# A change to a kernel

A Trainium2 kernel in raw Bass. Each change is traced through the code before it is run; then its result is given, and at the end why.

## The inputs

From the reference program:

~~~python
D_MODEL = 1024
BATCH = 1
SEQ = 256
DEPTH = 1
HEAD_DIM = 64
N_HEADS_DIL = 8
N_HEADS_MOBA = 8
N_HEADS_SELF = N_HEADS_DIL + N_HEADS_MOBA
DIL_WIDTH = N_HEADS_DIL * HEAD_DIM
MOBA_WIDTH = N_HEADS_MOBA * HEAD_DIM
MIX_WIDTH = DIL_WIDTH + MOBA_WIDTH
DILATION_PAIRS = ((128, 1), (512, 4), (2048, 16))
MOBA_BLOCK = 256
MOBA_TOPK = 3
MOBA_QCHUNK = 16
N_BUCKETS = 32
MAX_DISTANCE = 2048
N_MEM = 256
N_HEADS_MEM = 4
HEAD_DIM_MEM = D_MODEL // N_HEADS_MEM
D_FF = 2816
CONV_WIDTH = 3
EPS = 1e-6
NEG_INF = -1e30
DEPTH_2 = 2
GRID_W = 64
CTX_LEN = 256
N_Q_HEADS = 8
N_KV_HEADS = 2
GQA_GROUP = N_Q_HEADS // N_KV_HEADS
HEAD_DIM_2 = 128
ATTN_WIDTH = N_Q_HEADS * HEAD_DIM_2
KV_WIDTH = N_KV_HEADS * HEAD_DIM_2
ROPE_THETA = 10000.0
ROPE_FREQS = HEAD_DIM_2 // 4
Q_BLOCK = 128
ATTN_SCALE = 1.0 / math.sqrt(HEAD_DIM_2)
GMLP_WIDTH = D_MODEL
GMLP_GROUPS = 4
GMLP_GROUP_DIM = GMLP_WIDTH // GMLP_GROUPS
CHUNK = 128
CONV_WIDTH_2 = D_MODEL
CONV_KERNEL = 31
N_BRANCHES = 3
def setup_inputs(seed=0):
    out = dict(first_inputs(seed))
    for name, value in second_inputs(seed + 1).items():
        if name != "x":
            out[name + "_2"] = value
    return out
def setup_inputs(seed=0):
    import zlib
    import numpy as np
    out = dict(_drawn_inputs(seed))
    spreads = {}
    factors = {'g_out_dil': 4.975,
     'g_out_moba': 4.935,
     'g_cross': 8.0,
     'g_mem': 8.0,
     'g_ffn': 4.575,
     'conv_b': 6.783,
     'ctx_2': 2.95,
     'q_norm_g_2': 8.0,
     'k_norm_g_2': 8.0,
     'conv_b_2': 7.782,
     'conv_norm_b_2': 8.0}
    for name, (base, spread) in spreads.items():
        noise = np.random.default_rng([zlib.crc32(name.encode()), seed]).standard_normal(out[name].shape)
        drawn = base * np.exp(spread * noise) if base else spread * noise
        out[name] = __import__('jax').numpy.asarray(drawn.astype(out[name].dtype))
    for name, factor in factors.items():
        out[name] = (out[name] * factor).astype(out[name].dtype)
    return out
~~~

## The kernel

This version passes the check below. Parts that the changes do not touch are left out, as marked.

~~~python
import math
from contextlib import ExitStack
import numpy as np
import concourse.bass as bass
from concourse import mybir
F32 = mybir.dt.float32
F32R = mybir.dt.float32r
I32 = mybir.dt.int32
ALU = mybir.AluOpType
ACT = mybir.ActivationFunctionType
AX = mybir.AxisListType
P = 128
S = 256
D = 1024
KT = D // P
NQ = 4
NW = 512
# ... lines 18 to 25 left out
GRID_W, ROPE_THETA = 64, 10000.0
HD2, QH, KVH = 128, 8, 2
Q_OFF, K_OFF = 0, 1024
GU_OFF, GV_OFF, CG_OFF, GATE_OFF = 1536, 2560, 3584, 5632
TAPS2, PAD2 = 31, 15
GELU_A, GELU_B = 0.7978845608028654, 0.044715
LAYERS = 2
class Step:
    def __init__(self, kind, after=None, **args):
        self.kind, self.after = kind, after or {}
        self.of = args.get("of")
        self.l, self.s, self.h, self.g = args.get("l"), args.get("s"), args.get("h"), args.get("g")
        self.c, self.j, self.half = args.get("c"), args.get("j"), args.get("half")
        self.res, self.xn, self.src, self.dst = args.get("res"), args.get("xn"), args.get("src"), args.get("dst")
        self.slot, self.own, self.out = args.get("slot"), args.get("own"), args.get("out")
        self.scale, self.shift, self.imm, self.banks = (args.get(k) for k in ("scale", "shift", "imm", "banks"))
        self.ready, self.wait, self.tab, self.tk = (args.get(k) for k in ("ready", "wait", "tab", "tk"))
        self.rq, self.rk, self.gv, self.gu = (args.get(k) for k in ("rq", "rk", "gv", "gu"))
# ... lines 44 to 49 stand in the diff
def toeplitz_constants():
    d = np.arange(384) - (P - 1)
    n = np.maximum(d, 0)
    exact = N_BUCKETS // 2
# ... lines 54 to 63 left out
def rope_constants():
    freqs = HD2 // 4
    row = np.repeat(np.arange(S // GRID_W), GRID_W).astype(np.float32)
    col = np.tile(np.arange(GRID_W), S // GRID_W).astype(np.float32)
# ... lines 68 to 71 left out
def make_plan():
    jobs = []
    def job(evac, w, n0, typ, slot, k0=0, nk=KT, n=NW, ready=None, **args):
        units = [[0, 1], [2, 3], [4, 5], [6, 7]] if nk == 8 else [[0, 1], [2, 3], [4], [5]]
        jb = Step("job", evac=evac, w=w, n0=n0, typ=typ, slot=slot, k0=k0, nk=nk, cols=n, units=units,
                             ready=ready or {}, aux=[[], [], [], []], **args)
        jobs.append(jb)
        return jb
    def put(jb, q, kind, **args):
        p = Step(kind, **args)
        jb.aux[q].append(p)
        return p
# ... lines 84 to 87 left out
    def transposed(jb, q, src, slot, ready, scale=None, shift=None, imm=1.0, banks=(0, 1, 2, 3)):
        return put(jb, q, "T", src=src, slot=slot, scale=scale, shift=shift, imm=imm, banks=banks,
                   after={"pe": ready})
    ada = [dict(l=l, c=c) for l in range(LAYERS) for c in range(6 * D // NW)]
    n_ada = [0]
    def ada_job():
        a = ada[n_ada[0]]
        n_ada[0] += 1
        return job("ada", f"ada{a['l']}", a["c"] * NW, "C", None, l=a["l"], c=a["c"], ready={0: [("pp_c4", None, 0, 1)]})
# ... lines 97 to 103 stand in the diff
    put(j_qa, 1, "pp_c")
# ... lines 105 to 111 stand in the diff
    j_va.after = {"act": [("pp_cols2", None, 0, 1)]}
    j_qb = job("cp", "w_in", 1536, "W", 0, ready=u, dst=("RA", 0))
    j_qb.after = {"act": [("t_pe", t_m, 4, 4)]}
    j_kb = job("cp", "w_in", 2048, "W", 0, ready=u, dst=("RA", 1))
    j_vb = job("cp", "w_in", 2560, "A", 0, ready=u, dst=("Yc", 1))
    a3 = ada_job()
    um = quarters(t_m)
    j_km0 = job("cp", "w_kv", 0, "W", 1, ready=um, dst=("TT", 0))
# ... lines 120 to 126 stand in the diff
    last = None
    for g in range(8):
        h = hosts[g]
# ... lines 130 to 133 left out
    put(j_km1, 1, "ynS", half=0)
    put(j_vm0, 1, "ynM", half=0)
    put(j_vm1, 1, "ynL", slot=2, half=0)
    put(j_vm1, 3, "ynS", half=1)
    put(a5, 0, "ynM", half=1)
    put(a5, 2, "ynL", slot=2, half=1)
    y_ready = {0: [("yn_lo", None, 0, 1)], 2: [("yn_lo", None, 0, 2)]}
    j_o0 = job("res", "w_out", 0, "A", 2, ready=y_ready, res="x")
    ada_job()
    j_o1 = job("res", "w_out", 512, "A", 2, res="x")
# ... lines 144 to 150 stand in the diff
    mh = [ada_job() for _ in range(5)]
    mas = []
    for h in range(HEADS_MEM):
        m = put(mh[h], 0, "ma", h=h, slot=1, ready=[("cp_done", j_q1, 1, 1)])
        put(mh[h], 3, "maT", of=m)
        put(mh[h + 1], 1, "maV", of=m)
        mas.append(m)
    j_mo0 = job("res", "w_o", 0, "A", 1, ready={q: [("ma_lo", mas[q], 1, 1)] for q in range(4)}, res="x")
    j_mo1 = job("res", "w_o", 512, "A", 1, res="x")
    put(mh[4], 3, "ctx_load", after={"pool": [("ma_pv", mas[3], 1, 1)]})
    t_f = cross_norm(32, ada_job(), j_mo1)
    def gate_up(c):
        n = min(NW, FF1 - c * NW)
        slot = 1 + (c // 2) % 2
# ... lines 165 to 168 left out
    def down(k, ups, nk):
        r = {0: [("up_lo", ups[0], 1, 1)], 2: [("up_lo", ups[1], 1, 1)]}
        jbs = []
        for n in range(2):
            jbs.append(job("res", "w_down", n * NW, "A", 1 + k % 2, k0=k * KT, nk=nk, ready=r, res="x"))
            ada_job()
        return jbs
    def mods(jb, jt, l, s):
        m = put(jb, 0, "modfin", l=l, s=s)
        put(jt, 0, "modT", of=m)
# ... lines 179 to 181 left out
    d0 = down(0, ups[0:2], 8)
    ups += [gate_up(c) for c in range(4, 6)]
    d1 = down(1, ups[2:4], 8)
# ... lines 185 to 191 stand in the diff
    CONV_PE_AT = [(name, q) for name in ("gate2", "gate3", "branch2") for q in range(3)]
    def mixer(l, s, t_h, slots, tab=None, kvc=None):
        w = f"win{l}"
        own = 2 if s == "x" else 0
        h_, a_, b_ = slots
# ... lines 197 to 200 left out
        ga0 = add("ga0", "glu_a", w, CG_OFF, "W", h_, half=0, ready=quarters(t_h))
        gg0 = add("gg0", "glu_g", w, CG_OFF + D, "W", h_, half=0, of=ga0)
# ... lines 203 to 205 left out
        ga1 = add("ga1", "glu_a", w, CG_OFF + NW, "W", h_, half=1)
        gg1 = add("gg1", "glu_g", w, CG_OFF + D + NW, "W", h_, half=1, of=ga1)
        gv = [add(f"gv{c}", "gelu", w, GV_OFF + c * NW, "A", h_, dst=("RA", c)) for c in range(2)]
        gu = [add(f"gu{c}", "gelu", w, GU_OFF + c * NW, "A", h_, dst=("RB", c)) for c in range(2)]
        gates, branches = [], []
# ... lines 211 to 220 left out
        if kvc:
            rkc = put(ga0, 0, "rk", of=kvc, s="c", tab=tab)
            tkc = put(ga0, 3, "tk", of=rkc, own=0)
            ga0.after = {"act": [("tk_pe", tkc, 1, 1)]}
# ... lines 225 to 228 left out
        put(gv[0], 0, "gb", src=("gmlp_g", l))
        if (l, s) != (0, "x"):
            put(kv, 2, "wsT", l=l)
        kv.after = {"act": [("gl_o", gg0, 1, 1)]}
        rk = put(q0, 0, "rk", of=kv, s=s, tab=tab)
        q0.after = {"act": [("rk_done", rk, 1, 1)]}
# ... lines 235 to 241 stand in the diff
        hosts = [ga1, gg1, gv[0], gv[1], gu[0], gu[1], gates[0], gates[1], ba[0]]
        at, tq = [], [tq0]
        for h in range(QH + 1):
# ... lines 245 to 248 left out
            if h < QH:
                p = put(hosts[h], 0 if h else 2, "at", h=h, s=s, own=own, l=l, slot=a_, tk=tk, rq=tq[h // 4])
# ... lines 251 to 255 left out
            if h < QH:
# ... lines 257 to 259 left out
                    put(hosts[h], 3, "atS", of=p)
                at.append(p)
            if h == 2:
                tq.append(put(gv[0], 3, "tq", of=rq1, banks=(0, 1)))
# ... lines 264 to 272 stand in the diff
        bg[0].ready = bg[1].ready = quarters(t_g)
        gates[0].after = {"act": [("gl_o", gg1, 1, 1)]}
        cv0 = [put(kv, 0, "conv0", half=0, l=l, job=gg0), put(gv[1], 2, "conv0", half=1, l=l, job=gg1)]
        pe_taps = range(TAPS2 - len(CONV_PE_AT), TAPS2)
        ops = [(half, tap) for half in range(2) for tap in range(1, TAPS2) if half == 0 or tap not in pe_taps]
# ... lines 278 to 282 left out
        for name, n in zip(CONV_NAMES, CONV_AT[s]):
            for q in range(NQ):
                for half, tap in ops[n * q // NQ:n * (q + 1) // NQ]:
                    put(J[name], q, "conv", half=half, l=l, of=cv0[half], taps=[tap])
            ops = ops[n:]
# ... lines 288 to 294 stand in the diff
        wo[0].ready = {q: [lo_of(t1 if q < 2 else t2, q + 1)] for q in range(NQ)}
        wo[0].after = {"dve": [("ln_lo", lo[1], 1, 1)]}
# ... lines 297 to 302 stand in the diff
        i_, o1, o2 = slots
        f1, f2 = [], []
        def up2(c):
            f1.append(f10 if f10 and c == 0 else job("relu2", f"ff1{l}", c * NW, "W", i_, c=c, out=(o1, o2)[(c // 2) % 2], ready=quarters(t)))
        def dn(k):
            rr = {0: [("r2_lo", f1[2 * k], 1, 1)], 2: [("r2_lo", f1[2 * k + 1], 1, 1)]}
            for n in range(2):
                f2.append(job("acc0" if k == 0 else "accy" if k == 3 else "acc", f"ff2{l}", n * NW, "A", (o1, o2)[k % 2], k0=k * KT, ready=rr, j=n))
                f2[-1].first_of, f2[-1].before = f2[n], f2[max(0, len(f2) - 3)]
# ... lines 312 to 325 left out
    fin = Step("final", after={"act": [("res_done", d2[1], 1, 1)], "dve": [("res_done", d2[1], 1, 1)]})
    J["ga0"].aux[2].insert(0, fin)
    t = ffn(0, "c", ada_job(), wo[1], 0)
    f1, f2 = mlp_jobs(0, "c", t, (0, 1, 2))
    t_next = prenorm(f2[4], 0, f2[5], 0, 0, "x", 0, "RA", 0, [("fin_x", None, 0, 1)])
    last_f2 = f2[-1]
    J, wo = mixer(0, "x", t_next, (0, 1, 2))
    po_c = Step("po", res="c", wait=last_f2)
    J["ga0"].aux[0].insert(0, po_c)
    t = ffn(0, "x", ada_job(), wo[1], 0)
    f1, f2 = mlp_jobs(0, "x", t, (0, 1, 2))
    mods(f1[4], f1[5], 1, "c")
    mods(f2[2], f2[3], 1, "x")
    t_c1 = prenorm(f2[4], 0, f2[5], 0, 1, "c", 0, "RA", 0, po=po_c)
# ... lines 340 to 345 stand in the diff
    t = ffn(1, "x", f10, wo[1], 1, (0, 0, 0))
    f1, f2 = mlp_jobs(1, "x", t, (1, 0, 2), f10)
    tail = [Step("po", res="x", wait=f2[-1])]
    count = {}
    frees = dict(cp="cp_done", q="q_cp", kv="kv_cp", res="res_done", gelu="ge_out", glu_a="gl_a", glu_g="gl_th",
# ... lines 351 to 353 left out
    def number(x, kind):
        x.n = count.get(kind, 0)
        count[kind] = x.n + 1
    def use(p, banks, after):
        p.bank_free = {b: bank[b] for b in banks if b in bank}
        for b in banks:
            bank[b] = after
    gb_reader, gb_count, conv_ops = None, 0, 0
    for jb in jobs + [None]:
# ... lines 363 to 442 left out
    for i, jb in enumerate(jobs):
        jb.i = i
        jb.two_back = jobs[i - 2] if i >= 2 else None
# ... lines 446 to 458 left out
def value(e):
    name, x, per, i = e
    return i if x is None else x.n * per + i
def build(nc, A, out):
    jobs, tail = make_plan()
    with ExitStack() as ctx:
        def sb(name, shape, dt=F32):
            return ctx.enter_context(nc.sbuf_tensor(name, shape, dt))
        sem = {n: ctx.enter_context(nc.semaphore(n)) for n in SEMS}
# ... lines 468 to 478 left out
        RA, RB = sb("RA", [P, 2 * D]), sb("RB", [P, 2 * D])
# ... lines 480 to 487 left out
        ident, ones = sb("ident", [P, P]), sb("ones", [P, P])
        C1, C2, CW = sb("C1", [P, P]), sb("C2", [P, 88]), sb("CW", [P, LAYERS, TAPS2 * KT])
# ... lines 490 to 497 left out
        st = sb("st", [P, 16, 16])
# ... lines 499 to 501 left out
        aps = ctx.enter_context(nc.psum_tensor("aps", [P, 4, NW], F32))
        mod_dram = nc.dram_tensor("mod_dram", [LAYERS, 4, 6 * D], F32)
        grow_dram = nc.dram_tensor("grow_dram", [LAYERS, 2, 2, D], F32)
        toep_dram = nc.dram_tensor("toep_dram", [HEADS1, 384], F32)
        flat = {"RA": RA, "RB": RB, "qT": qT, "Yc": Yc, "xres": res["x"], "cres": res["c"]}
        def rows(t):
            return t[:, :].rearrange("p (m d) -> p m d", m=2)
# ... lines 509 to 517 left out
        def column(spec, kt):
# ... lines 519 to 522 left out
            _, l, s, which = spec
# ... lines 524 to 527 left out
        def wait(eng, *events):
            for e in events:
                eng.wait_ge(sem[e[0]], value(e))
        def ev(name, x, per=1, i=1):
            return (name, x, per, i)
# ... lines 533 to 542 left out
        def t_step(p, b):
            if len(p.banks) == 4:
                return 1
            return 1 if b in (0, 3) else 3
        block = ctx.enter_context(nc.Block())
        @block.sync
        def _(sp):
            def load(dst, src, name):
                sp.dma_start(dst, src).then_inc(sem[name], 16)
# ... lines 552 to 562 left out
            sp.dma_start(out[0].rearrange("(m p) d -> p m d", p=P), rows(res["x"])).then_inc(sem["out_st"], 16)
            sp.wait_ge(sem["out_st"], 16)
        @block.gpsimd
        def _(pool):
            def load(dst, src, name):
                pool.dma_start(dst, src).then_inc(sem[name], 16)
            pool.memset(ident[:], 0.0).then_inc(sem["ident_ready"], 1)
# ... lines 570 to 600 left out
            def bias_load(g):
                src = bass.AP(tensor=toep_dram, offset=g * 4 * 384, ap=[[1, P], [384, 4], [1, S]])
# ... lines 603 to 608 left out
            def ctx_load(p):
                wait(pool, *p.after["pool"])
# ... lines 611 to 629 left out
            def gb(p):
                if p.free:
                    wait(pool, p.free)
                if p.src[0] == "g_final":
                    src = A["g_final"]
                elif p.src[0] == "gmlp_g":
                    src = A["gmlp_norm_g"][p.src[1]]
                else:
                    _, l, s, k = p.src
                    src = grow_dram.ap()[l, 1 if s == "c" else 0, k]
# ... lines 640 to 652 left out
            stages = dict(wsT=ws_load, toep=toep, ba=ba, ctx_load=ctx_load, modfin=modfin, modT=mod_t, gb=gb, tab=tab)
# ... lines 654 to 662 left out
        def _(pe):
# ... lines 664 to 667 left out
            def pp_c(p):
                free(p)
                pe.wait_ge(sem["c_in"], 32)
                nc.tensor.transpose(aps[:, 3, 0:16], PR[0:16, 6, :], ident[0:16, 0:16]).then_inc(sem["pp_pc"], 1)
            def pp(p):
# ... lines 673 to 675 left out
                nc.tensor.transpose(aps[:, 0, 0:P], PR[:, 0, :], ident[:]).then_inc(sem["pp_pe"], 1)
            def pp2(p):
                free(p)
                pe.wait_ge(sem["pr_in2"], 16 * 16)
                nc.tensor.transpose(aps[:, 0, 0:88], PR[0:88, 1, :], ident[0:88, 0:88])
                for i in range(4):
                    t = nc.tensor.transpose(aps[:, 1 + i // 2, 124 * (i % 2):124 * (i % 2) + 124], PR[0:124, 2 + i, :],
                                            ident[0:124, 0:124])
                t.then_inc(sem["pp_pe2"], 1)
            def toep(p):
                free(p)
# ... lines 687 to 702 stand in the diff
                q_, k_ = (qT[:, 0:4 * S], qT[:, 4 * S:8 * S]) if p.g < 4 else (RA[:, 0:4 * S], RA[:, 4 * S:8 * S])
                c = (p.g % 4) * S
                for hh in range(2):
                    r = slice(HD1 * hh, HD1 * hh + HD1)
# ... lines 707 to 709 left out
            def baT(p):
                free(p)
                for hh in range(2):
                    wait(pe, ev("ba_pn", p.of, 2, hh + 1))
                    for k in range(3):
                        t = nc.tensor.transpose(aps[:, 2 + hh, k * P:(k + 1) * P], Pb[:, hh, k * P:(k + 1) * P], ident[:])
# ... lines 716 to 727 left out
            def yn_sum(p):
                pe.wait_ge(sem["ones_ready"], 1)
                pe.wait_ge(sem["yn_sq"], p.half + 1)
# ... lines 731 to 760 left out
            def mod_t(p):
                free(p)
                wait(pe, ev("mf_sum", p.of))
                nc.tensor.transpose(aps[:, 3, 0:48], MF[:, 0, :], ident[0:48, 0:48]).then_inc(sem["mf_pe"], 1)
            def tq(p):
# ... lines 766 to 783 left out
            def at(p):
                wait(pe, ev("tk_cp", p.tk), ev("tq_cp", p.rq))
                kv = p.h // (QH // KVH)
                for m in range(2):
                    wait(pe, p.bank_free[m])
# ... lines 789 to 815 left out
            def spatial(p):
                wait(pe, ev("gn_done", p.of))
                g_ = rows(RA)
                for g in range(4):
                    wait(pe, p.bank_free[g])
# ... lines 821 to 845 left out
            def ln_var(p):
                free(p)
                wait(pe, ev("ln_sq", p.of))
                ln_sum(p, RB, 3).then_inc(sem["ln_vs"], 1)
            stages = dict(pp_c=pp_c, pp=pp, pp2=pp2, toep=toep, T=T, ba=ba, baT=baT, baV=baV, ynM=yn_sum, ma=ma, maT=maT, maV=maV,
# ... lines 851 to 888 left out
        def _(act):
            A_ = nc.scalar.activation
            steps = [0]
            def link(ins):
                steps[0] += 1
                ins.then_inc(sem["act_step"], 1)
                act.wait_ge(sem["act_step"], steps[0])
            def squares(src, junk, line, name):
                for m in range(2):
                    A_(junk[:, m, :], src[:, m, :], ACT.Square, accum_out=st[:, line, m:m + 1]).then_inc(sem[name], 1)
            def pn_stat(p):
                wait(act, *p.after["act"])
                x, junk = rows(res[p.res]), rows(flat[p.xn])
                for m in range(2):
                    if p.po:
                        wait(act, ev("po_x", p.po, 2, m + 1))
                    A_(junk[:, m, :], x[:, m, :], ACT.Square, accum_out=st[:, p.n % 2, m:m + 1]).then_inc(sem["pn_ss"], 1)
            def final(p):
                wait(act, *p.after["act"])
                squares(rows(res["x"]), rows(RB), 4, "fin_ss")
            def T(p):
                if p.scale:
                    wait(act, ("pp_cols", None, 0, 1) if p.scale[0] == "C1" else ("mf_c", None, 0, MODS[p.scale[1:3]] + 1))
                for b in p.banks:
                    wait(act, ev("t_pe", p, 4, b + 1))
                    if p.scale:
                        for i in range(2):
                            k = 2 * b + i
                            t = A_(ohi[:, p.slot, k, :], aps[:, b, i * S:(i + 1) * S], ACT.Identity,
                                   scale=column(p.scale, k), bias=column(p.shift, k) if p.shift else 0.0)
                    else:
                        t = A_(ohi[:, p.slot, 2 * b:2 * b + 2, :], tiles(bank(b), 2), ACT.Copy, scale=p.imm)
                    t.then_inc(sem["t_hi"], t_step(p, b))
            def pp_c(p):
                act.wait_ge(sem["pp_pc"], 1)
                A_(csb[:, 0, :], aps[:, 3, 0:16], ACT.Tanh, scale=0.5).then_inc(sem["pp_th"], 1)
            def ba(p):
                d0 = 16 + (p.n % 2) * 16
                for hh in range(2):
                    wait(act, ev("ba_nm", p, 2, hh + 1))
                    for m in range(2):
                        x = Pb[:, hh, 0:P] if m == 0 else Pb[:, hh, P:3 * P]
                        t = A_(x, x, ACT.Exp, bias=den[:, d0 + 2 * hh + m:d0 + 2 * hh + m + 1],
                               accum_out=den[:, d0 + 4 + 2 * hh + m:d0 + 5 + 2 * hh + m])
# ... lines 933 to 939 left out
            def baV(p):
                wait(act, ev("ba_pv", p.of))
                A_(RB[:, p.of.g * S:(p.of.g + 1) * S], aps[:, 0, 0:S], ACT.Copy).then_inc(sem["ba_y"], 1)
            def yn_squares(p):
                y = RB[:, p.half * 4 * S:(p.half + 1) * 4 * S]
                act.wait_ge(sem["ba_y"], 4 * (p.half + 1))
# ... lines 946 to 949 left out
                A_(AB[:], y, ACT.Square).then_inc(sem["yn_sq"], 1)
            def yn_hi(p):
                y = RB[:, p.half * 4 * S:(p.half + 1) * 4 * S]
                act.wait_ge(sem["yn_y"], p.half + 1)
                A_(ohi[:, p.slot, 4 * p.half:4 * p.half + 4, :], tiles(y, 4), ACT.Copy).then_inc(sem["yn_hi"], 1)
# ... lines 955 to 968 left out
            def maV(p):
                wait(act, ev("ma_pv", p.of))
                A_(ohi[:, p.of.slot, 2 * p.of.h:2 * p.of.h + 2, :], tiles(bank(2), 2), ACT.Copy).then_inc(sem["ma_hi"], 1)
# ... lines 972 to 974 left out
            def tq(p):
# ... lines 976 to 982 left out
            def atE(p):
# ... lines 984 to 989 left out
                for m in range(2):
                    u = (p.h // 4) * 8 + m * 4 + p.h % 4
                    A_(Pb[:, m, 0:nk], aps[:, m, 0:nk], ACT.Exp, scale=st[:, 3, u:u + 1],
                       bias=den[:, d0 + 2 + m:d0 + 3 + m], accum_out=den[:, d0 + 4 + m:d0 + 5 + m]).then_inc(sem["at_p"], 1)
            def atS(p):
# ... lines 995 to 998 left out
                for m in range(2):
                    t = A_(Pb[:, m, 0:nk], Pb[:, m, 0:nk], ACT.Identity, scale=den[:, d0 + 6 + m:d0 + 7 + m], bias=0.0)
# ... lines 1001 to 1005 left out
                    act.wait_ge(sem["at_pv"], p.n)
                A_(PTb[:, 0:nk], aps[:, 2:4, :].rearrange("p a b -> p (a b)")[:, 0:nk], ACT.Copy).then_inc(sem["at_pt"], 1)
            def atH(p):
# ... lines 1009 to 1016 stand in the diff
                    t = A_(Yc[:, k * S:(k + 1) * S], GLP[:, k, 0:S], ACT.Identity, scale=CW[:, p.l, k:k + 1],
                           bias=C2[:, 44 * p.l + 32 + k:44 * p.l + 33 + k])
                t.then_inc(sem["cv_first"], 1)
            def diag(p):
# ... lines 1021 to 1023 left out
                for i in range(4):
                    t = A_(Pb[:, p.n % 2, i * P:(i + 1) * P], ident[:], ACT.Copy,
                           scale=CW[:, p.l, p.tap * KT + 4 + i:p.tap * KT + 5 + i])
                t.then_inc(sem["dg_ready"], 1)
            def ln_mu(p):
                wait(act, ev("ln_d", p), p.rb_free)
                A_(RB[:], Yc[:], ACT.Square).then_inc(sem["ln_sq"], 1)
            def ln_out(p):
                wait(act, ev("ln_n", p.of))
                half = slice(p.half * 4 * S, (p.half + 1) * 4 * S)
# ... lines 1034 to 1038 left out
                A_(RB[:, half], Yc[:, half], ACT.Tanh, scale=0.5).then_inc(sem["ln_th"], 1)
                wait(act, ev("ln_r", p))
                A_(ohi[:, p.slot, 4 * p.half:4 * p.half + 4, :], tiles(RB[:, half], 4), ACT.Copy,
                   scale=0.5).then_inc(sem["ln_hi"], 1)
            stages = dict(pn_stat=pn_stat, final=final, T=T, pp_c=pp_c, ba=ba, baT=baT, baV=baV, ynS=yn_squares, ynL=yn_hi, ma=ma,
                          maT=maT, maV=maV, wsT=wsT_, tq=tq, tk=tk, atE=atE, atS=atS, atT=atT, atH=atH, gv_sq=gv_sq,
                          conv0=conv0, diag=diag, ln_mu=ln_mu, ln_out=ln_out)
            LATE = ("conv0", "diag")
# ... lines 1047 to 1055 left out
            def q_rows(jb, g):
                A_(rows(RA)[:, :, jb.c * NW:(jb.c + 1) * NW], tiles(g, 2), ACT.Copy)
                A_(TT[:, 0, :], g, ACT.Square).then_inc(sem["q_cp"], 1)
            def kv_rows(jb, g):
# ... lines 1060 to 1062 left out
                A_(tiles(AB[:, 2 * S:4 * S], 2), gt[:, :, 0:S], ACT.Square).then_inc(sem["kv_cp"], 1)
            def gelu(jb, g):
                link(A_(TT[:, 0, :], g, ACT.Square))
                A_(TT[:, 0, :], TT[:, 0, :], ACT.Copy, scale=GELU_A * GELU_B, bias=GELU_A).then_inc(sem["ge_sq"], 1)
            def gelu_tanh(jb, g):
                wait(act, ev("ge_z", jb))
                A_(TT[:, 1, :], TT[:, 0, :], ACT.Tanh).then_inc(sem["ge_t"], 1)
            def glu_a(jb, g):
                A_(AB[:], g, ACT.Copy).then_inc(sem["gl_a"], 1)
            def glu_g(jb, g):
                A_(TT[:, 1, :], g, ACT.Tanh, scale=0.5).then_inc(sem["gl_th"], 1)
            def gate(jb, g):
                A_(AB[:] if jb.n % 2 == 0 else TT[:, 1, :], g, ACT.Tanh, scale=0.5).then_inc(sem["ga_th"], 1)
# ... lines 1076 to 1085 left out
            def acc0(jb, g):
                A_(rows(RB)[:, :, jb.j * NW:(jb.j + 1) * NW], tiles(g, 2), ACT.Copy).then_inc(sem["ac_cp"], 1)
            def sum_squares(jb, src):
                for m in range(2):
                    A_(Pb[:, m, :], src[:, m, :], ACT.Square,
                       accum_out=st[:, 5, 2 * jb.j + m:2 * jb.j + m + 1]).then_inc(sem["y_sq"], 1)
# ... lines 1092 to 1104 left out
            def cgate_tanh(jb, g):
                n = jb.cols // P
                wait(act, ev("cg_v", jb))
                A_(TT[:, 1, 0:n * S], Yc[:, 0:n * S], ACT.Tanh, scale=0.5).then_inc(sem["cg_t"], 1)
            def up(jb, g):
# ... lines 1110 to 1112 left out
                A_(ohi[:, jb.out, k:k + n, :], tiles(TT[:, 0, 0:n * S], n), ACT.Copy, scale=0.5).then_inc(sem["up_hi"], 1)
# ... lines 1114 to 1130 left out
            for jb in jobs + [None]:
# ... lines 1132 to 1134 left out
                for q in range(NQ):
# ... lines 1136 to 1138 left out
                    if q == NQ - 1 and jb.evac in evacs:
                        act.wait_ge(used[NQ - 1], jb.i + 1)
                        wait(act, *jb.after.get("act", []))
# ... lines 1142 to 1151 left out
        def _(dve):
            tt, ts, stt = nc.vector.tensor_tensor, nc.vector.tensor_scalar, nc.vector.scalar_tensor_tensor
            steps = [0]
            conv_ops = [0]
            def link(ins):
                steps[0] += 1
                ins.then_inc(sem["dve_step"], 1)
                dve.wait_ge(sem["dve_step"], steps[0])
            def f32(x):
                return x.bitcast(F32)
            def rsqrt(y, x, t):
                link(ts(t.bitcast(I32), x.bitcast(I32), 1, None, ALU.logical_shift_right))
                link(ts(y.bitcast(I32), t.bitcast(I32), -1.0, MAGIC, ALU.mult, ALU.add))
                for _ in range(3):
                    link(tt(t, y, y, ALU.mult))
                    link(stt(t, t, -0.5, x, ALU.mult, ALU.mult))
                    link(stt(y, t, 1.5, y, ALU.add, ALU.mult))
            def rms(line, n, scale, out_scale=None):
                a = st[:, line, 0:n]
                w = st[:, 7 + line, :]
                link(ts(a, a, scale, EPS, ALU.mult, ALU.add))
                rsqrt(w[:, 0:n], a, w[:, 8:8 + n])
                if out_scale:
                    link(ts(w[:, 0:n], w[:, 0:n], out_scale, None, ALU.mult))
                return w
            def pn_stat(p):
                wait(dve, *p.after["dve"])
                if p.po:
                    wait(dve, ev("po_x", p.po, 2, 2))
                wait(dve, ev("pn_ss", p, 2, 2))
# ... lines 1182 to 1189 stand in the diff
                w = rms(4, 2, 1.0 / D)
                dve.wait_ge(sem["gb_in"], 16 * p.gb)
                x = rows(res["x"])
# ... lines 1193 to 1195 left out
            def po(p):
                wait(dve, p.wait.free)
                dve.wait_ge(sem["y_sq"], 4 * (p.n + 1))
                link(tt(st[:, 5, 0:2], st[:, 5, 0:2], st[:, 5, 2:4], ALU.add))
                w = rms(5, 2, 1.0 / D)
                x, y = rows(res[p.res]), rows(RB)
                if p.n and p.res == "x":
                    dve.wait_ge(sem["po_x"], 2 * p.n)
                for m in range(2):
                    stt(x[:, m, :], y[:, m, :], w[:, m:m + 1], x[:, m, :], ALU.mult, ALU.add).then_inc(sem["po_x"], 1)
            def T(p):
                if p.scale:
                    wait(dve, ("pp_cols", None, 0, 1) if p.scale[0] == "C1" else ("mf_c", None, 0, MODS[p.scale[1:3]] + 1))
                for b in p.banks:
# ... lines 1210 to 1225 left out
                    t.then_inc(sem["t_lo"], t_step(p, b))
            def pp_c(p):
# ... lines 1228 to 1232 left out
                tt(chi[:, :, 2:4], c, f32(chi[:, :, 0:2]), ALU.subtract).then_inc(sem["pp_c4"], 1)
            def pp(p):
                dve.wait_ge(sem["pp_pe"], 1)
                nc.vector.tensor_copy(C1[:], aps[:, 0, 0:P]).then_inc(sem["pp_cols"], 1)
# ... lines 1237 to 1243 left out
            def toep(p):
                dve.wait_ge(sem["tp_pe"], 1)
                tt(TR, aps[0:HEADS1, 3, 0:384], MSK, ALU.add).then_inc(sem["tp_r"], 1)
# ... lines 1247 to 1271 left out
            def yn_scale(p):
                rs, x, t_ = GB[:, 0:S], GB[:, S:2 * S], GB[:, 2 * S:3 * S]
                dve.wait_ge(sem["yn_ss"], p.half + 1)
                dve.wait_ge(sem["tp_st"], 16)
                ts(x, aps[:, 2, 0:S], 2.0, EPS, ALU.mult, ALU.add).then_inc(sem["yn_ms"], 1)
                dve.wait_ge(sem["yn_ms"], p.half + 1)
# ... lines 1278 to 1282 left out
            def yn_lo(p):
                wait(dve, ("yn_y", None, 0, p.half + 1), ("yn_hi", None, 0, p.half + 1))
# ... lines 1285 to 1287 left out
            def ma(p):
# ... lines 1289 to 1291 left out
                ts(den[:, d0 + 2:d0 + 4], den[:, d0:d0 + 2], HD_MEM ** -0.5, None, ALU.mult).then_inc(sem["ma_nm"], 1)
# ... lines 1293 to 1302 left out
            def modfin(p):
                dve.wait_ge(sem["mf_in"], 80 * (p.n + 1))
                link(tt(MF[:, 0, :], MF[:, 0, :], MF[:, 1, :], ALU.add))
                tt(MF[:, 0, :], MF[:, 0, :], MF[:, 2, :], ALU.add).then_inc(sem["mf_sum"], 1)
            def mod_t(p):
# ... lines 1308 to 1315 left out
                tt(MF[:, 3, :], MF[:, 3, :], MF[:, 0, :], ALU.mult).then_inc(sem["mf_r"], 1)
# ... lines 1317 to 1367 left out
            def at(p):
# ... lines 1369 to 1372 left out
                link(nc.vector.tensor_reduce(den[:, d0:d0 + 2], aps[:, 0:2, 0:nk], AX.X, ALU.max, negate=True))
                tt(den[:, d0 + 2:d0 + 4], den[:, d0:d0 + 2], st[:, 3, u:u + 5:4], ALU.mult).then_inc(sem["at_nb"], 1)
# ... lines 1375 to 1377 left out
                wait(dve, ev("at_p", p, 2, 2))
                nc.vector.reciprocal(den[:, d0 + 6:d0 + 8], den[:, d0 + 4:d0 + 6]).then_inc(sem["at_r"], 1)
            def atL(p):
                wait(dve, ev("at_hi", p.of))
# ... lines 1382 to 1388 stand in the diff
                for m in range(2):
                    t = stt(x[:, m, :], x[:, m, :], w[:, m:m + 1], GB[:], ALU.mult, ALU.mult)
                t.then_inc(sem["gn_done"], 1)
            def spatial(p):
                wait(dve, ev("ge_out", p.gu[1]))
                x = rows(RB)
# ... lines 1395 to 1414 left out
            def ln_mu(p):
                wait(dve, ev("ln_mean", p))
                y = tiles(Yc[:], KT)
                tt(y, y, aps[:, 2, 0:S].unsqueeze(1).to_broadcast([P, KT, S]), ALU.subtract).then_inc(sem["ln_d"], 1)
            def ln_var(p):
# ... lines 1420 to 1424 left out
                tt(y, y, r.unsqueeze(1).to_broadcast([P, KT, S]), ALU.mult).then_inc(sem["ln_n"], 1)
            def ln_out(p):
                half, ks = slice(p.half * 4 * S, (p.half + 1) * 4 * S), slice(4 * p.half, 4 * p.half + 4)
                wait(dve, ev("ln_th", p))
                stt(RB[:, half], RB[:, half], 1.0, Yc[:, half], ALU.add, ALU.mult).then_inc(sem["ln_r"], 1)
# ... lines 1430 to 1432 left out
            stages = dict(pn_stat=pn_stat, final=final, po=po, T=T, pp_c=pp_c, pp=pp, pp2=pp2, toep=toep, ba=ba, ynM=yn_scale, ynL=yn_lo, ma=ma,
                          maV=maV, modfin=modfin, modT=mod_t, rope=rope, rq=rq, rk=rk, at=at, atR=atR, atL=atL, gv_norm=gv_norm, spatial=spatial,
                          conv=conv, diag_add=diag_add, ln_mu=ln_mu, ln_var=ln_var, ln_out=ln_out)
            LATE = ("conv", "ynM", "diag_add", "rq", "rk", "gv_norm", "final")
            def res_add(jb, g):
# ... lines 1438 to 1441 left out
                tt(x, x, tiles(g, 2), ALU.add).then_inc(sem["res_done"], 1)
            def gelu(jb, g):
                t0 = TT[:, 0, :]
                wait(dve, ev("ge_sq", jb))
                tt(t0, t0, g, ALU.mult).then_inc(sem["ge_z"], 1)
            def gelu_out(jb, g):
                wait(dve, ev("ge_t", jb))
                stt(rows(flat[jb.dst[0]])[:, :, jb.dst[1] * NW:(jb.dst[1] + 1) * NW], tiles(TT[:, 1, :], 2), 1.0, tiles(g, 2),
                    ALU.add, ALU.mult).then_inc(sem["ge_out"], 1)
# ... lines 1451 to 1454 left out
            def branch(jb, g):
# ... lines 1456 to 1461 left out
                else:
                    link(stt(tiles(TT[:, 0, :], 2), gt, 1.0, tiles(g, 2), ALU.add, ALU.mult))
                    dve.wait_ge(sem["br_out"], jb.n)
                    tt(x, x, tiles(TT[:, 0, :], 2), ALU.add).then_inc(sem["br_out"], 1)
            def relu2(jb, g):
                t_ = TT[:, jb.n % 2, :]
                wait(dve, ev("r2_relu", jb))
                tt(t_, t_, t_, ALU.mult).then_inc(sem["r2_sq"], 1)
            def relu2_lo(jb, g):
# ... lines 1471 to 1473 left out
                tt(olo[:, jb.out, k:k + 4, :], tiles(t_, 4), f32(ohi[:, jb.out, k:k + 4, :]), ALU.subtract).then_inc(sem["r2_lo"], 1)
            def acc(jb, g):
# ... lines 1476 to 1479 left out
                y = rows(RB)[:, :, jb.j * NW:(jb.j + 1) * NW]
                tt(y, y, tiles(g, 2), ALU.add).then_inc(sem["ac_add"], 1)
            def gain(jb, src):
                j = slice(jb.j * NW, (jb.j + 1) * NW)
                dve.wait_ge(sem["gb_in"], 16 * jb.gb)
                for m in range(2):
# ... lines 1486 to 1491 stand in the diff
                dve.wait_ge(used[NQ - 1], jb.i + 1)
                y = rows(RB)[:, :, jb.j * NW:(jb.j + 1) * NW]
                wait(dve, ("ac_add", jb.before, 1, 1))
                tt(y, y, tiles(g, 2), ALU.add).then_inc(sem["y_add"], 1)
                dve.wait_ge(sem["y_add"], jb.n + 1)
                gain(jb, y)
            def cgate(jb, g):
                n = jb.cols // P
                wait(dve, ev("cg_cp", jb))
                for tap in (2, 1, 0):
                    for i in range(n):
                        k = 4 * jb.c + i
                        y, x = Yc[:, i * S:(i + 1) * S], GLP[:, i, PAD2 - 2 + tap:PAD2 - 2 + tap + S]
                        w = C1[:, 62 + tap * NT1 + k:63 + tap * NT1 + k]
# ... lines 1506 to 1516 left out
            def up(jb, g):
# ... lines 1518 to 1521 left out
                tt(t0, AB[:, 0:n * S], g[:, 0:n * S], ALU.mult).then_inc(sem["up_mul"], 1)
# ... lines 1523 to 1531 left out
            def split(jb, q):
                dve.wait_ge(hi_done[q], jb.i + 1)
                tt(part(wlo, jb, q), part(raw, jb, q), f32(part(whi, jb, q)), ALU.subtract).then_inc(lo_done[q], 1)
            link(nc.vector.memset(MF[:, :, :].rearrange("p a b -> p (a b)"), 1.0))
            link(nc.vector.memset(chi[:, :, :].rearrange("p a b -> p (a b)").bitcast(F32), 0.0))
            for q in range(NQ):
                for p in jobs[0].first[q]:
                    stages[p.kind](p)
                split(jobs[0], q)
            for jb in jobs + [None]:
                if jb is None:
                    po(tail[0])
                    break
# ... lines 1545 to 1551 stand in the diff
                        evacs[jb.evac](jb, psum_job(jb))
                    if nxt:
                        split(nxt, q)
                    if q == NQ - 1 and jb.evac in second:
                        second[jb.evac](jb, psum_job(jb))
                    for p in jb.aux[q]:
                        if p.kind in LATE:
                            stages[p.kind](p)
# ... lines 1560 to 1564 left out
def views(t):
    A = {k: t[k] for k in ("rel_bias", "g_final", "onehot", "mask", "cos2", "sinpm")}
# ... lines 1567 to 1591 left out
~~~

## The check

Each version is built for the chip and then run in the instruction-level simulator with its race detector on. The run must end, and the outputs must be finite and agree with the reference within bounds. A version can fail by a data race, a semaphore race, a deadlock, NaN or inf, wrong values, a read of memory that it has not written, or a refusal by the build. The simulator fills memory that was never written with NaN and refuses most reads of bytes that still belong to an earlier tile.

## Change 1, to the kernel above

~~~diff
--- before.py
+++ after.py
@@ -44,6 +44,7 @@
         self.job, self.taps, self.rb_free = (args.get(k) for k in ("job", "taps", "rb_free"))
         self.tap, self.last = args.get("tap"), args.get("last")
         self.po = args.get("po")
+        self.then = []
         self.gate, self.first = args.get("gate"), args.get("first")
         self.evac, self.w, self.n0, self.typ = (args.get(k) for k in ("evac", "w", "n0", "typ"))
         self.k0, self.nk, self.cols, self.units, self.aux = (args.get(k) for k in ("k0", "nk", "cols", "units", "aux"))
@@ -97,7 +98,7 @@
     j_qa = job("cp", "w_in", 0, "W", 0, dst=("qT", 0))
     st_x = put(j_qa, 0, "pn_stat", res="x", xn="RB", after={"act": [("x_in", None, 0, 16)], "dve": [("x_in", None, 0, 16)]})
     put(j_qa, 0, "pp")
-    t_x = transposed(j_qa, 0, "RB", 0, [("pn_xn", st_x, 1, 1)], scale=("C1", 0))
+    t_x = transposed(j_qa, 0, "RB", 0, [("pn_xn", st_x, 2, 2)], scale=("C1", 0))
     u = quarters(t_x)
     j_qa.ready = u
     j_qa.first, j_qa.aux[0] = [j_qa.aux[0][:1], [], j_qa.aux[0][1:], []], []
@@ -105,7 +106,7 @@
     j_ka = job("cp", "w_in", 512, "W", 0, ready=u, dst=("qT", 1))
     st_m = put(j_ka, 0, "pn_stat", res="c", xn="RA", after={"act": [("m_in", None, 0, 16)], "dve": [("m_in", None, 0, 16)]})
     put(j_ka, 1, "toep")
-    t_m = transposed(j_ka, 3, "RA", 1, [("pn_xn", st_m, 1, 1)], scale=("C1", 8))
+    t_m = transposed(j_ka, 3, "RA", 1, [("pn_xn", st_m, 2, 2)], scale=("C1", 8))
     ada_job()
     j_va = job("cp", "w_in", 1024, "A", 0, ready=u, dst=("Yc", 0))
     put(j_va, 1, "pp2")
@@ -120,7 +121,7 @@
     j_km1 = job("cp", "w_kv", 512, "W", 1, ready=um, dst=("TT", 1))
     a4 = ada_job()
     j_vm0 = job("cp", "w_kv", 1024, "A", 1, ready=um, dst=("cres", 0))
-    j_vm0.after = {"act": [("pn_xn", st_m, 1, 1)]}
+    j_vm0.after = {"act": [("pn_xn", st_m, 2, 2)]}
     j_vm1 = job("cp", "w_kv", 1536, "A", 1, ready=um, dst=("cres", 1))
     hosts = [j_qb, j_kb, j_vb, a3, j_km0, j_km1, j_vm0, j_vm1]
     srcs = {0: [("cp_done", j_va, 1, 1)], 1: [("cp_done", j_vb, 1, 1)]}
@@ -144,7 +145,7 @@
     def cross_norm(col, jb, wait_job):
         st = put(jb, 0, "pn_stat", res="x", xn="RB",
                  after={"act": [("res_done", wait_job, 1, 1)], "dve": []})
-        return transposed(jb, 2, "RB", 0, [("pn_xn", st, 1, 1)], scale=("C1", col))
+        return transposed(jb, 2, "RB", 0, [("pn_xn", st, 2, 2)], scale=("C1", col))
     t_c = cross_norm(24, ada_job(), j_o1)
     j_q0 = job("cp", "w_q", 0, "W", 0, ready=quarters(t_c), dst=("qT", 0))
     j_q1 = job("cp", "w_q", 512, "W", 0, dst=("qT", 1))
@@ -185,7 +186,7 @@
     d2 = down(2, ups[4:6], 6)
     def prenorm(jb, q, jt, qt, l, s, which, xn, slot, wait=(), po=None):
         st = put(jb, q, "pn_stat", res=s, xn=xn, after={"act": wait, "dve": wait}, po=po)
-        return transposed(jt, qt, xn, slot, [("pn_xn", st, 1, 1)], scale=("gs", l, s, which), shift=("sh", l, s, which))
+        return transposed(jt, qt, xn, slot, [("pn_xn", st, 2, 2)], scale=("gs", l, s, which), shift=("sh", l, s, which))
     CONV_NAMES = ["kv", "q0", "q1", "ga1", "gg1", "gv0", "gv1", "gu0", "gu1", "gate0", "gate1", "branch0", "branch1", "gate2",
                   "gate3", "branch2"]
     CONV_AT = {"x": [2, 1, 0, 2, 0, 3, 3, 0, 3, 4, 4, 5, 6, 6, 6, 6], "c": [2, 2, 0, 2, 0, 2, 2, 0, 2, 3, 4, 6, 7, 6, 7, 6]}
@@ -235,7 +236,7 @@
         tk = put(q1, 2, "tk", of=rk, own=own)
         rq0 = put(q1, 0, "rq", of=q0, s=s, tab=tab)
         q1.after = {"act": [("rq_done", rq0, 1, 1)]}
-        tq0 = put(ga1, 0, "tq", of=rq0, banks=(0, 1))
+        tq0 = put(ga1, 1, "tq", of=rq0, banks=(0, 1))
         rq1 = put(gg1, 0, "rq", of=q1, s=s, tab=tab)
         ga1.after = {"act": [("tk_pe", tk, 1, 1)]}
         gg1.after = {"act": [("rq_done", rq1, 1, 1)]}
@@ -264,9 +265,10 @@
         ba[0].ready = ba[1].ready = {q: [("at_lo", at[2 * q + 1], 1, 1)] for q in range(NQ)}
         for c in range(2):
             gv[c].after = {"dve": [("tq_pe", tq[c], 1, 1)]}
-        put(gu[0], 0, "gv_sq", gv=gv)
-        gvn = put(gu[0], 1, "gv_norm")
-        put(gu[1], 0, "gb", src=("grow", l, s, 0))
+        put(gv[1], 1, "gv_sq", gv=gv, half=0)
+        put(gu[0], 1, "gv_sq", gv=gv, half=1)
+        gvn = put(gu[0], 3, "gv_norm")
+        put(gates[0], 0, "gb", src=("grow", l, s, 0))
         sp = put(ba[0], 3, "spatial", l=l, of=gvn, gu=gu)
         ba[0].after = {"dve": [("sp_done", sp, 1, 1)]}
         t_g = transposed(ba[1], 2, "RB", b_, [("sp_done", sp, 1, 1)], imm=0.5)
@@ -288,7 +290,7 @@
         put(bg[1], 0, "diag_add", of=dg)
         lm = put(gates[4], 0, "ln_mu", l=l, rb_free=("t_pe", t_g, 4, 4))
         put(gates[4], 3, "ln_var", of=lm)
-        lo = [put(gates[5], 1 + 2 * h, "ln_out", of=lm, l=l, slot=b_, half=h) for h in range(2)]
+        lo = [put(gates[5], 2 * h, "ln_out", of=lm, l=l, slot=b_, half=h) for h in range(2)]
         co[0].ready = co[1].ready = {0: [("ln_lo", lo[0], 1, 1)], 2: [("ln_lo", lo[1], 1, 1)]}
         t1 = transposed(co[1], 2, "RA", a_, [("br_out", co[0], 1, 1)], imm=0.5, banks=(0, 1))
         t2 = transposed(wo[0], 1, "RA", a_, [("br_out", co[1], 1, 1)], imm=0.5, banks=(2, 3))
@@ -297,6 +299,7 @@
         return J, wo
     def ffn(l, s, host, wait, slot, qs=(0, 1, 2)):
         po = put(host, qs[0], "po", res=s, wait=wait)
+        wait.then.append(po)
         put(host, qs[0], "gb", src=("grow", l, s, 1))
         return prenorm(host, qs[1], host, qs[2], l, s, 1, "RB", slot, po=po)
     def mlp_jobs(l, s, t, slots, f10=None):
@@ -340,6 +343,7 @@
     kvc = job("kv", "win1", K_OFF, "A", 0, ready=quarters(t_c1), own=0)
     tab = put(f2[6], 0, "tab", l=1, s="x")
     po = put(kvc, 0, "po", res="x", wait=f2[-1])
+    f2[-1].then.append(po)
     t_next = prenorm(kvc, 1, kvc, 3, 1, "x", 0, "RB", 1, po=po)
     J, wo = mixer(1, "x", t_next, (1, 0, 2), tab, kvc)
     f10 = job("relu2", "ff11", 0, "W", 1, c=0, out=0)
@@ -687,16 +691,17 @@
                 pe.wait_ge(sem["rb_in"], 48)
                 mm(aps[0:HEADS1, 3, 0:384], tabT[:], OH, start=True, stop=True).then_inc(sem["tp_pe"], 1)
             def T(p):
-                wait(pe, *p.after["pe"])
                 src = rows(flat[p.src])
-                for b in p.banks:
-                    if b in p.bank_free:
+                for m, b in [(0, b) for b in p.banks] + [(1, b) for b in p.banks]:
+                    for name, x, per, i in p.after["pe"]:
+                        wait(pe, ev(name, x, 2, m + 1) if name == "pn_xn" else ev(name, x, per, i))
+                    if m == 0 and b in p.bank_free:
                         wait(pe, p.bank_free[b])
                     for i in range(2):
-                        for m in range(2):
-                            t = nc.tensor.transpose(aps[:, b, i * S + m * P:i * S + m * P + P],
-                                                    src[:, m, (2 * b + i) * P:(2 * b + i + 1) * P], ident[:])
-                    t.then_inc(sem["t_pe"], t_step(p, b))
+                        t = nc.tensor.transpose(aps[:, b, i * S + m * P:i * S + m * P + P],
+                                                src[:, m, (2 * b + i) * P:(2 * b + i + 1) * P], ident[:])
+                    if m:
+                        t.then_inc(sem["t_pe"], t_step(p, b))
             def ba(p):
                 free(p)
                 wait(pe, *p.ready)
@@ -1009,8 +1014,11 @@
                 wait(act, ev("at_pv", p.of))
                 A_(ohi[:, p.of.slot, p.of.h, :], aps[:, 2, 0:S], ACT.Copy).then_inc(sem["at_hi"], 1)
             def gv_sq(p):
-                wait(act, ev("ge_out", p.gv[1]))
-                squares(rows(RA), rows(RB), 6, "gn_ss")
+                wait(act, ev("ge_out", p.gv[p.half]))
+                j = slice(p.half * NW, (p.half + 1) * NW)
+                for m in range(2):
+                    A_(rows(RB)[:, m, j], rows(RA)[:, m, j], ACT.Square,
+                       accum_out=st[:, 6, 2 * p.half + m:2 * p.half + m + 1]).then_inc(sem["gn_ss"], 1)
             def conv0(p):
                 wait(act, ev("gl_o", p.job))
                 for k in range(4 * p.half, 4 * p.half + 4):
@@ -1182,8 +1190,7 @@
                 w = rms(p.n % 2, 2, 1.0 / D)
                 x, y = rows(res[p.res]), rows(flat[p.xn])
                 for m in range(2):
-                    t = ts(y[:, m, :], x[:, m, :], w[:, m:m + 1], None, ALU.mult)
-                t.then_inc(sem["pn_xn"], 1)
+                    ts(y[:, m, :], x[:, m, :], w[:, m:m + 1], None, ALU.mult).then_inc(sem["pn_xn"], 1)
             def final(p):
                 wait(dve, *p.after["dve"])
                 dve.wait_ge(sem["fin_ss"], 2)
@@ -1382,7 +1389,8 @@
                 tt(olo[:, p.of.slot, p.of.h, :], aps[:, 2, 0:S], f32(ohi[:, p.of.slot, p.of.h, :]),
                    ALU.subtract).then_inc(sem["at_lo"], 1)
             def gv_norm(p):
-                wait(dve, ev("gn_ss", p, 2, 2))
+                wait(dve, ev("gn_ss", p, 4, 4))
+                link(tt(st[:, 6, 0:2], st[:, 6, 0:2], st[:, 6, 2:4], ALU.add))
                 w = rms(6, 2, 0.25 / D, 0.5)
                 dve.wait_ge(sem["gb_in"], 16 * p.gb)
                 x = rows(RA)
@@ -1486,6 +1494,8 @@
                     dve.wait_ge(sem["y_sq"], 2 * jb.y + m + 1)
                     t = tt(rows(RB)[:, m, j], src[:, m, :], GB[:, j], ALU.mult)
                 t.then_inc(sem["y_cp"], 1)
+                for p in jb.then:
+                    po(p)
             def ycp(jb, g):
                 gain(jb, tiles(g, 2))
             def accy(jb, g):
@@ -1545,7 +1555,7 @@
                 nxt = jobs[jb.i + 1] if jb.i + 1 < len(jobs) else None
                 for q in range(NQ):
                     for p in jb.aux[q]:
-                        if p.kind in stages and p.kind not in LATE:
+                        if p.kind in stages and p.kind not in LATE and not (p.kind == "po" and p in p.wait.then):
                             stages[p.kind](p)
                     if q == NQ - 1 and jb.evac in evacs:
                         wait(dve, *jb.after.get("dve", []))
~~~

### Trace

1. Hunks in order.
- `Step`: new list `then`.
- `t_x`, `t_m`, `j_vm0.after`, `cross_norm`, `prenorm`: `pn_xn` events go from (1,1) to (2,2).
- `tq0`: `ga1` quarter 0 to quarter 1 (aps banks 0, 1).
- `gv_sq` becomes two steps, `gv[1]` q1 and `gu[0]` q1; `gv_norm` moves to `gu[0]` q3; the grow `gb` moves to `gates[0]` q0 (RB, RA, GB, `st` line 6, `gn_ss`).
- `ln_out`: `gates[5]` q1/q3 to q0/q2 (RB, Yc, ohi/olo slot `b_`).
- `ffn` and `kvc`: `po` is appended to the `then` of the job it waits for.
- PE `T`: loop order becomes half m outside, bank inside.
- ACT `gv_sq`: one 512-column half each.
- DVE `pn_stat`: an increment per half; `gv_norm`: waits for 4 and adds partial sums; `gain` runs `po`; the aux loop skips such a `po`.

2. `pn_xn` counts. `pn_stat` now increments after m=0 and after m=1. For step n=0 the values are 1 and 2, for n=1 they are 3 and 4. In `T`, `ev(name, x, 2, m + 1)` gives 2n+1, then 2n+2. `j_vm0` gets 2n+2, the full row. All increments come from one engine in order, as `po_x` already does with `ev("po_x", p.po, 2, m + 1)`. Every printed creator of the event was converted. Closed on the printed lines.

3. PE `T`, four banks. The sequence is (0,0),(0,1),(0,2),(0,3),(1,0)...(1,3). Bank freedom is awaited at m=0, before the first write to each bank. `t_pe` is incremented only when m=1, by 1 per bank: 4n+1 to 4n+4. ACT waits `ev("t_pe", p, 4, b + 1)`, so bank 0 is read while PE writes bank 1. Those are different banks, and the Trainium skill's PSUM page puts collisions at bank × quadrant.

With banks (0,1) the steps are 1 and 3: bank 0 is read at 4n+1, bank 1 at 4n+2 or later, which is met only at 4n+4. With (2,3) they are 3 then 1: bank 2 at 4n+3, bank 3 at 4n+4. Each m covers its own 128 columns of both i slots, so bank coverage is the same as before. The transposes do not accumulate, so reordering within a bank loses nothing.

4. Can awaiting all bank frees before the first `t_pe` deadlock? DVE `T` and ACT `T` stay in one quarter until every bank has been served. A free that came only after those stages would therefore have blocked the old loop too, at its last bank. Frees from earlier stages do not depend on this `T`. The m=1 wait needs only DVE `pn_stat`, which precedes DVE `T` in the same or an earlier quarter. Closed.

5. `tq0` at `ga1` q1. Does the first attention head wait before its producer? `at` waits `ev("tq_cp", p.rq)` on PE. The host is `put(hosts[h], 0 if h else 2, "at", ...)`, so h=0 sits in `ga1` q2. PE and ACT therefore reach `tq0` in q1 first. h=1 is in `gg1` q0, later still. `gv[0]` waits `tq_pe` of `tq[0]` before overwriting RA columns 0 to 511, and `gv[0]` follows `ga1`. Bank 0 and 1 frees are computed by the walk over jobs; that code is left out. No cycle appears.

6. `gv_sq`. Half 0 at `gv[1]` q1 waits `ge_out` of `gv[0]`, issued by DVE at `gv[0]` q3, and reads RA columns 0:512, exactly that job's destination. Half 1 at `gu[0]` q1 waits for `gv[1]` and reads 512:1024. Accumulators are columns 0,1 and 2,3 of `st` line 6, and `gn_ss` reaches 4 per mixer. `ev("gn_ss", p, 4, 4)` gives 4, 8, 12. `gv_norm` adds columns 2:4 into 0:2 with a `link`, then `rms(6, 2, 0.25 / D, 0.5)` uses the same total over 1024 columns. The work line is 13, so nothing overlaps.

7. RB as junk is now written earlier, at `gv[1]`. Who still needs RB? `po_c` reads it on DVE in `ga0`; the `ge_out` of `gv[0]` comes after that on DVE's in-order queue. The layer-1 transposes from RB finished before `ga0`'s matmuls could run. ACT `final` wrote junk there, and DVE `final` waits for it (`fin_ss`) before DVE raises `ge_out` of `gv[0]`. The `gu` outputs write RB later: DVE waits `ge_t`, which ACT issues after the corresponding squares (half 0 at `gv[1]`, half 1 at `gu[0]` q1, `gu[1]` later). The rope bodies are left out, so scratch use of RB there cannot be seen; but `rq1`, in `gg1` q0, precedes `ge_out` of `gv[0]` on DVE anyway.

8. `gv_norm` at `gu[0]` q3 is in DVE `LATE`, hence after `gelu_out`. Its four counts come from ACT stages in `gu[0]` q1 or earlier. It reads the GB loaded at `gv[0]` q0. The grow load stays behind it: `gates[0]` q0 follows `gu[0]` q3, and `gb` waits `p.free`. `spatial` on PE waits `gn_done` in `ba[0]` q3, later. The grow row is first needed by `gain`, much later. Closed.

9. `ln_out` at `gates[5]` q0. It needs `ln_n` from DVE `ln_var` in `gates[4]` q3, a non-LATE stage, so the producer comes earlier. The handshake `ln_th`, `ln_r`, `ln_hi` stays inside the quarter on both engines. Does slot `b_` still feed `bg` matmuls? `ln_n` depends on PE `ln_var` at `gates[4]` q3; PE matmuls complete in program order per the Trainium skill's TensorE page. The job order of `bg[1]` against `gates[4]` is partly left out, but the dependence holds if `bg[1]` comes first, as the reuse of RB and the names in `CONV_NAMES` suggest.

10. `po` inside `gain`. After the m=1 product, `y_cp` is raised and `po` does `wait(dve, p.wait.free)`. Does that cover the product writes? The `frees` entry for these jobs is left out. However, `po(tail[0])` already runs straight after the last `accy` job's `gain`, the same neighbourhood, so that event must order RB there. For a `ycp` job the bank is itself read by `gain`'s products, so its free can only be their completion.

`y_sq` reaches 4(p.n+1): `gain` already waits 2·jb.y+2, which with jb.y=2n+1 is 4n+4. No new waiting on ACT arises.

11. Numbering of `po`: layer-0 c ffn, `po_c`, layer-0 x ffn, `kvc`, layer-1 ffn, tail: 0 to 5. Execution keeps that order, since each moved `po` runs at its waited job and no other `po` lies between. `po_x` waits of 2·p.n therefore hold. `po_c` and the tail are not in any `then`: `p in p.wait.then` is false for `po_c`, so it still runs in the aux loop, and no step runs twice or not at all. `gain` runs only with `jb` a `Step`, so `then` exists.

12. The earlier residual write: res x or c is last read by an earlier `pn_stat` and res adds, all before the waited job. The following `pn_stat` on ACT waits `po_x` per half before writing RB junk, so the RB reads by `po` stay protected. `po` touches no GB, so the next `gb` load is unaffected.

13. Weighing: no printed line shows a certain fault. The riskiest new access is `po` reading RB right behind `gain`, closed by `wait(dve, p.wait.free)` as the tail already does; next is `gv_sq` writing RB at `gv[1]`, closed by the `ge_out` wait. Residual doubt lies in left-out rope, bank-walk and `gb` bookkeeping. The forecast is a pass.

Verdict before the run: it passes the check (chance of passing: 84 in 100).

### Result

The version passed the check.

## Why change 1 passed

A near version failed with a data race:

~~~text
RaceCondition: Single-core race (core 0)
WRITE(RB) without proper synchronization with prior op WRITE(RB) which is Activation instruction #504, but this WRITE is only synchronized with Activation instructions through #502.
Prior Instruction I-16442 : ACT Activation wait:S[ge_out]>=2 out=[dt.float32@RB_set:[[2048, 128], [1, 1024]], dt.float32@st_set+96:[[256, 128], [1, 1]]] in=[dt.float32@RA_set:[[2048, 128], [1, 1024]], 0, 1, 0] func=ActivationFunctionType.Square  update:S[gn_ss]++1
[cut]
~~~

From that version to this one:

~~~diff
--- before.py
+++ after.py
@@ -266,7 +266,8 @@
         for c in range(2):
             gv[c].after = {"dve": [("tq_pe", tq[c], 1, 1)]}
-        put(gates[0], 0, "gv_sq", gv=gv)
-        gvn = put(gates[0], 1, "gv_norm")
-        put(gates[1], 0, "gb", src=("grow", l, s, 0))
+        put(gv[1], 1, "gv_sq", gv=gv, half=0)
+        put(gu[0], 1, "gv_sq", gv=gv, half=1)
+        gvn = put(gu[0], 3, "gv_norm")
+        put(gates[0], 0, "gb", src=("grow", l, s, 0))
         sp = put(ba[0], 3, "spatial", l=l, of=gvn, gu=gu)
         ba[0].after = {"dve": [("sp_done", sp, 1, 1)]}
@@ -1014,6 +1015,9 @@
                 A_(ohi[:, p.of.slot, p.of.h, :], aps[:, 2, 0:S], ACT.Copy).then_inc(sem["at_hi"], 1)
             def gv_sq(p):
-                wait(act, ev("ge_out", p.gv[1]))
-                squares(rows(RA), rows(RB), 6, "gn_ss")
+                wait(act, ev("ge_out", p.gv[p.half]))
+                j = slice(p.half * NW, (p.half + 1) * NW)
+                for m in range(2):
+                    A_(rows(RB)[:, m, j], rows(RA)[:, m, j], ACT.Square,
+                       accum_out=st[:, 6, 2 * p.half + m:2 * p.half + m + 1]).then_inc(sem["gn_ss"], 1)
             def conv0(p):
                 wait(act, ev("gl_o", p.job))
@@ -1386,5 +1390,6 @@
                    ALU.subtract).then_inc(sem["at_lo"], 1)
             def gv_norm(p):
-                wait(dve, ev("gn_ss", p, 2, 2))
+                wait(dve, ev("gn_ss", p, 4, 4))
+                link(tt(st[:, 6, 0:2], st[:, 6, 0:2], st[:, 6, 2:4], ALU.add))
                 w = rms(6, 2, 0.25 / D, 0.5)
                 dve.wait_ge(sem["gb_in"], 16 * p.gb)
~~~

The fragile place is RB. `gv_sq` uses it as scratch for the squares, and the two `gu` jobs write their real results there (`dst=("RB", c)`). The squares must therefore finish before `gelu_out` writes.

What orders the two is `wait(dve, ev("ge_t", jb))` in `gelu_out`, together with the hosts `put(gv[1], 1, ..., half=0)` and `put(gu[0], 1, ..., half=1)`. ACT issues the squares of each half before the Tanh that raises `ge_t` for the `gu` job owning that half. The Trainium skill's PSUM page calls the ScalarE queue strict FIFO and says that an increment attached to an engine instruction fires on its completion.

The near version put both full-width squares in `gates[0]` q0, behind both `gu` jobs. Its message names Activation #504: a Square over 1024 columns with `wait:S[ge_out]>=2`, updating `gn_ss`. The other write knew ACT only through #502. #504 is the first square, m=0: `st_set+96` is line 6, column 0 of `st`. Likely #502 is the Tanh of `gu[1]`, and the unnamed write the `gelu_out` of `gu[1]`. By the code, late squares could also destroy finished `gu` values.

The rule, that a wait covers only what ACT issued up to the increment, comes from the message and the code. The kernel before the change was protected in the same way, by the host `gu[0]` q0.

On a chip. No chip run of this version is shown, and a pass in the simulator leaves that open.

The trace in hindsight. The forecast was right. Step 7 decided it: "DVE waits `ge_t`, which ACT issues after the corresponding squares", with the host of each half recounted correctly.

Step 13 gives only part of the order where it says "`gv_sq` writing RB at `gv[1]`, closed by the `ge_out` wait". That wait covers the RA read and earlier DVE work. The near version held `ge_out` >= 2 and still raced; against the later `gu` writes, `ge_t` and the host order close it.

Step 9 guessed the order of `bg[1]` and `gates[4]`. Step 10 inferred `p.wait.free` and `jb.y=2n+1`; steps 5 and 7 left out bank walk and rope bodies. The pass settles these doubts for the checker only.

To carry over. When a stage that uses a buffer as scratch moves to a later host job, check that it still issues before the increment on which the buffer's next writer waits. The scratch stage's own wait on an earlier producer does not order that later writer.
